# A change to a kernel

A Trainium2 kernel in Tile for eight cores. Each change is traced through the code before it is run; then its result is given, and at the end why.

## The inputs

From the reference program:

~~~python
D_MODEL = 1024
BATCH = 1
SEQ = 512
DEPTH = 1
HEAD_DIM = 64
SWA_HEADS = 8
SWA_KV_HEADS = 2
SWA_GROUP = SWA_HEADS // SWA_KV_HEADS
WINDOW = 128
DIFF_HEADS = 4
DIFF_VDIM = 2 * HEAD_DIM
BLOCK = 128
D_FF = 2816
CONV_WIDTH = 3
RMS_EPS = 1e-6
NEG_INF = -1e30
SWA_Q = SWA_HEADS * HEAD_DIM
SWA_KV = SWA_KV_HEADS * HEAD_DIM
DIFF_QK = DIFF_HEADS * 2 * HEAD_DIM
DIFF_V = DIFF_HEADS * DIFF_VDIM
IN_COLS = SWA_Q + 2 * SWA_KV + 2 * DIFF_QK + DIFF_V + 2 * D_MODEL
kernel_name = "hybrid_swa_sink_diffattn_alibi_convffn_adaln"
_drawn_inputs = setup_float32
def setup_float32(seed: int = 0) -> dict:
    key = jax.random.key(0)
    ks = jax.random.split(key, 20)
    nrm = lambda k, shape, s: jax.random.normal(k, shape, jnp.float32) * s
    D = D_MODEL
    return {
        "x": nrm(ks[0], (BATCH, SEQ, D), 1.0),
        "c": nrm(ks[1], (BATCH, D), 1.0),
        "w_ada": nrm(ks[2], (DEPTH, D, 6 * D), 0.5 * D ** -0.5),
        "b_ada": nrm(ks[3], (DEPTH, 6 * D), 0.02),
        "norm1_g": 1.0 + nrm(ks[4], (DEPTH, D), 0.02),
        "w_in": nrm(ks[5], (DEPTH, D, IN_COLS), D ** -0.5),
        "swa_sinks": nrm(ks[6], (DEPTH, SWA_HEADS), 1.0),
        "diff_lambda": nrm(ks[7], (DEPTH, 4, HEAD_DIM), 0.1),
        "diff_subln_g": 1.0 + nrm(ks[8], (DEPTH, DIFF_VDIM), 0.02),
        "w_branch_swa": nrm(ks[9], (DEPTH, SWA_Q, D), SWA_Q ** -0.5),
        "w_branch_diff": nrm(ks[10], (DEPTH, DIFF_V, D), DIFF_V ** -0.5),
        "w_out": nrm(ks[11], (DEPTH, D, D), D ** -0.5),
        "norm2_g": 1.0 + nrm(ks[12], (DEPTH, D), 0.02),
        "w_up": nrm(ks[13], (DEPTH, D, 2 * D_FF), D ** -0.5),
        "conv_w": nrm(ks[14], (DEPTH, CONV_WIDTH, D_FF), CONV_WIDTH ** -0.5),
        "conv_b": nrm(ks[15], (DEPTH, D_FF), 0.02),
        "w_down": nrm(ks[16], (DEPTH, D_FF, D), D_FF ** -0.5),
        "final_g": 1.0 + nrm(ks[17], (D,), 0.02),
    }
def setup_float32(seed=0):
    import zlib
    import numpy as np
    out = dict(_drawn_inputs(seed))
    spreads = {}
    factors = {'norm1_g': 8.0,
     'swa_sinks': 100.505,
     'diff_lambda': 3.973,
     'diff_subln_g': 27.309,
     'norm2_g': 8.0,
     'conv_b': 22.233,
     'final_g': 24.826}
    for name, (base, spread) in spreads.items():
        noise = np.random.default_rng([zlib.crc32(name.encode()), seed]).standard_normal(out[name].shape)
        drawn = base * np.exp(spread * noise) if base else spread * noise
        out[name] = __import__('jax').numpy.asarray(drawn.astype(out[name].dtype))
    for name, factor in factors.items():
        out[name] = (out[name] * factor).astype(out[name].dtype)
    return out
def setup_inputs():
    return {k: jnp.asarray(v).astype(jnp.bfloat16) for k, v in setup_float32(0).items()}
~~~

## The kernel

This version passes the check below.

~~~python
import ml_dtypes
import numpy as np
from concourse import mybir, bass
import concourse.tile as tile
BF = mybir.dt.bfloat16
F16 = mybir.dt.float16
F32 = mybir.dt.float32
ALU = mybir.AluOpType
ACTF = mybir.ActivationFunctionType
GROUPS = [list(range(8))]
EPS = 1e-6
ALL8 = ("core_a", "core_b", "hbm")
def input_shard_spec():
    return {
        "c": (None, ALL8),
        "w_ada": (None, ALL8, None),
        "norm2_g": (None, ALL8),
        "final_g": (ALL8,),
        "swa_sinks": (None, ("core_b", "hbm")),
        "w_branch_swa": (None, None, ALL8),
        "w_branch_diff": (None, None, ALL8),
        "w_out": (None, None, ALL8),
        "w_down": (None, None, ALL8),
    }
def _neg_bias_tables():
    q = np.arange(128)[:, None]
    swa = np.zeros((8, 128, 2, 384), np.float32)
    dif = np.zeros((8, 128, 512), np.float32)
    for core in range(8):
        p, j = core % 4, core // 4
        delta = 128 * (1 + j) + q - np.arange(384)[None, :]
        for e in range(2):
            slope = 2.0 ** -(2 * p + e + 1)
            swa[core, :, e, :] = np.where((delta >= 0) & (delta < 128), slope * delta, 1e30)
        delta = 128 * (2 + j) + q - np.arange(512)[None, :]
        dif[core] = np.where(delta >= 0, 2.0 ** (-2.0 * (p + 1)) * (delta - 256), 1e30)
    return swa.astype(ml_dtypes.bfloat16), dif.astype(ml_dtypes.bfloat16)
def kernel(tc, ins, outs):
    nc = tc.nc
    swa_np, dif_np = _neg_bias_tables()
    swa_tab = nc.inline_tensor(swa_np.reshape(8, 128, 768), name="swa_tab")
    dif_tab = nc.inline_tensor(dif_np, name="dif_tab")
    id_tab = nc.inline_tensor(np.eye(128, dtype=np.float32), name="id_tab")
    out = outs[0][0]
    pid = nc.sync.partition_id()
    pid_v = nc.vector.partition_id()
    qoff = [nc.vector.snap((pid_v & 4) * 32 + 256 * h) for h in range(2)]
    doff = nc.vector.snap(pid_v * 128)
    pr = pid & 3
    kvg = (pid >> 1) & 1
    w_in = ins["w_in"][0]
    w_ada = ins["w_ada"][0]
    w_up = ins["w_up"][0].rearrange("(k p) c -> p k c", p=128)
    w_in_v = w_in.rearrange("(k p) c -> p k c", p=128)
    x = ins["x"][0]
    with (
        tc.sbuf_pool(name="sb", bufs=1) as sb,
        tc.sbuf_pool(name="wk", bufs=2) as wk,
        tc.psum_pool(name="mm", bufs=3) as pmm,
        tc.psum_pool(name="sc", bufs=3) as psc,
        tc.psum_pool(name="tr", bufs=2) as ptr,
    ):
        T = lambda shape, dt, name: sb.tile(shape, dt, name=name)
        g_mod = T([128, 8, 16], F32, "g_mod")
        g_att = [T([128, 8, 256], F16, f"g_att{i}") for i in range(2)]
        g_mrg = [T([128, 8, 256], F16, f"g_mrg{i}") for i in range(2)]
        g_x1 = [T([128, 8, 256], BF, f"g_x1{i}") for i in range(2)]
        g_xs = [T([128, 8, 2], F32, f"g_xs{i}") for i in range(2)]
        g_act = [[T([128, 8, 256], BF, f"g_act{i}{t}") for t in range(3)] for i in range(2)]
        g_fin = [T([128, 8, 256], BF, f"g_fin{i}") for i in range(2)]
        g_fs = [T([128, 8, 2], F32, f"g_fs{i}") for i in range(2)]
        g_modb = T([128, 8, 24], F32, "g_modb")
        g_modc = T([128, 8, 8], F32, "g_modc")
        shared = [g_mod, g_modb, g_modc, *g_att, *g_mrg, *g_x1, *g_xs, *g_act[0], *g_act[1], *g_fin, *g_fs]
        crow = T([1, 128], BF, "crow")
        rows = T([64, 128], BF, "rows")
        rows2 = T([2, 128], BF, "rows2")
        rowsb = T([4, 384], BF, "rowsb")
        xs = [T([128, 1024], BF, f"x{b}") for b in range(4)]
        wada1 = T([128, 2048], BF, "wada1")
        wada2 = T([128, 4096], BF, "wada2")
        wqa = T([128, 8, 128], BF, "wqa")
        wqd = T([128, 8, 128], BF, "wqd")
        wkd = T([128, 8, 128], BF, "wkd")
        wka = T([128, 8, 2, 64], BF, "wka")
        wv = T([128, 8, 192], BF, "wv")
        wg = T([128, 8, 2, 128], BF, "wg")
        nbs = T([128, 2, 384], BF, "nbs")
        nbd = T([128, 512], BF, "nbd")
        wba = T([128, 4, 128], BF, "wba")
        wbd = T([128, 4, 128], BF, "wbd")
        wo = T([128, 8, 128], BF, "wo")
        wup = T([128, 8, 2, 384], BF, "wup")
        wdn = T([128, 8, 3, 128], BF, "wdn")
        xown = T([128, 4, 128], BF, "xown")
        snk = T([128, 2], BF, "snk")
        lamr = T([128, 4, 64], BF, "lamr")
        fgb = T([128, 128], BF, "fgb")
        idf = T([128, 128], F32, "idf")
        order, queued = [], []
        def after(inst, dep, cls):
            tc.add_manual_dep(
                inst.ins, dep.ins.name, mybir.DependencyInfo(cls, mybir.DependencyReason.DATA), reason="dma pacing")
        def D(o, i, small=False, depth=3):
            inst = nc.sync.dma_start(o, i)
            if order:
                after(inst, order[-1], mybir.DependencyClass.NoSync)
            order.append(inst)
            if not small:
                if len(queued) >= depth:
                    after(inst, queued[-depth], mybir.DependencyClass.Sync)
                queued.append(inst)
            return inst
        DA = nc.scalar.dma_start
        nc.vector.memset(rows[:], 0.0)
        nc.vector.memset(wdn[:, 7, :, :], 0.0)
        ncol = T([128, 4], F32, "ncol")
        nc.vector.memset(ncol[:], -0.5)
        tjunk = T([128, 1], F32, "tjunk")
        nc.scalar.activation(tjunk[:], ncol[:, 0:1], ACTF.Exp)
        D(crow[:], ins["c"][:, :], True)
        D(wada1[:], w_ada[:, 0:2048])
        for b in range(2):
            D(xs[b][:], x[128 * b:128 * b + 128, :])
        DA(idf[:], id_tab[:, :])
        nc.gpsimd.dma_start(rows[0:48, :], ins["b_ada"][0].rearrange("(a b) -> a b", a=48))
        nc.gpsimd.dma_start(rows[48:56, :], ins["norm1_g"][0].rearrange("(a b) -> a b", a=8))
        def load_rest():
            D(wkd[:], w_in_v[:, :, bass.ds(pr * 128 + 1280, 128)])
            for b in range(2, 4):
                D(xs[b][:], x[128 * b:128 * b + 128, :])
            D(rows2[0:1, :], ins["norm2_g"][:, :], True)
            D(rows2[1:2, :], ins["diff_subln_g"][:, :], True)
            D(snk[:], ins["swa_sinks"][:, :].partition_broadcast(128).rearrange("p o c -> p (o c)"), True)
            D(lamr[:], ins["diff_lambda"][0].partition_broadcast(128), True)
            D(wqd[:], w_in_v[:, :, bass.ds(pr * 128 + 768, 128)])
            D(nbd[:], dif_tab[bass.ds(pid, 1), :, :].rearrange("o p c -> (o p) c"))
            D(wv[:, :, 64:192], w_in_v[:, :, bass.ds(pr * 128 + 1792, 128)])
            D(wka[:, :, 0, :], w_in_v[:, :, bass.ds(kvg * 64 + 512, 64)])
            D(wv[:, :, 0:64], w_in_v[:, :, bass.ds(kvg * 64 + 640, 64)])
            D(wqa[:], w_in_v[:, :, bass.ds(pr * 128, 128)])
            D(nbs[:].rearrange("p e c -> p (e c)"), swa_tab[bass.ds(pid, 1), :, :].rearrange("o p c -> (o p) c"))
            for g in range(2):
                D(wg[:, :, g, :], w_in_v[:, :, bass.ds(pid * 128 + 2304 + 1024 * g, 128)])
            D(wada2[:, 0:3072], w_ada[:, 2048:5120])
            D(wba[:], ins["w_branch_swa"][0].rearrange("(k p) c -> p k c", p=128))
            D(wbd[:], ins["w_branch_diff"][0].rearrange("(k p) c -> p k c", p=128))
            D(wo[:], ins["w_out"][0].rearrange("(k p) c -> p k c", p=128))
            uoff = nc.s_assert_within(nc.sync.snap(pid * 384 - (pid >> 2) * ((pid >> 1) & 1) * (pid & 1) * 256), 0, 2432)
            D(rowsb[0:3, :], ins["conv_w"][0][:, bass.ds(uoff, 384)], True)
            D(rowsb[3:4, :], ins["conv_b"][:, bass.ds(uoff, 384)], True)
            wupv = w_up.rearrange("p k (g c) -> p k g c", g=2)
            for g in range(2):
                for k in (0, 4):
                    D(wup[:, k:k + 4, g, :], wupv[:, k:k + 4, g, bass.ds(uoff, 384)], depth=2)
            D(wada2[:, 3072:4096], w_ada[:, 5120:6144], depth=2)
            wd = ins["w_down"][0]
            wdv = wd[0:2688, :].rearrange("(r p t) c -> p r (t c)", r=7, t=3)
            for r, n in ((0, 4), (4, 3)):
                D(wdn[:, r:r + n, :, :].rearrange("p r t c -> p r (t c)"), wdv[:, r:r + n, :], depth=1)
            D(wdn[86:128, 7, :, :].rearrange("p t c -> p (t c)"), wd[2690:2816, :].rearrange("(p t) c -> p (t c)", t=3))
            D(wdn[85:86, 7, 1:3, :].rearrange("p t c -> p (t c)"), wd[2688:2690, :].rearrange("(p t) c -> p (t c)", t=2))
            D(fgb[:], ins["final_g"][:].partition_broadcast(128))
        load_rest()
        idh = T([128, 128], F16, "idh")
        idb = T([128, 128], BF, "idb")
        nc.vector.tensor_copy(idh[:], idf[:])
        nc.vector.tensor_copy(idb[:], idf[:])
        ones = T([128, 128], F16, "ones")
        nc.vector.memset(ones[:], 1.0)
        acth = T([128, 3, 514], F16, "acth")
        def rsqrt_into(dst, ssq, n, w):
            t = wk.tile([128, w], F32, name="rsq_t", bufs=4)
            nc.vector.tensor_scalar(t[:], ssq, 1.0 / n, EPS, op0=ALU.mult, op1=ALU.add)
            nc.gpsimd.tensor_tensor(dst, t[:], ncol[:, 0:w], op=ALU.pow)
        with tc.collective(replica_groups=GROUPS, shared_outs=[t[:] for t in shared], sems=len(shared)) as cc:
            sems = list(cc.sems)
            def send(dst, src):
                s = sems.pop(0)
                inc = cc.remote_dma_broadcast_einops(dst[:], src, remote_sem=s, repeat="R p f -> S p R f")
                cc.wait_inc(s, inc, acquire=[dst[:]])
            def send_sums(dst, ms):
                t = wk.tile([128, 2], F32, name="sums")
                nc.vector.tensor_scalar(t[:], ms, EPS / 8, None, op0=ALU.add)
                send(dst, t[:])
            def total(dst, g):
                nc.vector.tensor_reduce(dst[:], g[:].rearrange("p r b -> p b r"), axis=mybir.AxisListType.X, op=ALU.add)
            first = len(nc.cur_bb.bb.instructions)
            one1 = T([1, 1], BF, "one1")
            nc.vector.memset(one1[:], 1.0)
            ps_c0 = ptr.tile([128, 1], F32, name="tr")
            nc.tensor.matmul(ps_c0[:], crow[:], one1[:], start=True, stop=True)
            th = T([128, 1], F32, "th")
            nc.scalar.activation(th[:], ps_c0[:], ACTF.Tanh, scale=0.5)
            cs = T([128, 1], F32, "cs")
            nc.vector.scalar_tensor_tensor(cs[:], th[:], 1.0, ps_c0[:], op0=ALU.add, op1=ALU.mult)
            cs2 = T([128, 2], BF, "cs2")
            nc.vector.tensor_scalar(cs2[:, 0:1], cs[:], 0.5, None, op0=ALU.mult)
            nc.vector.scalar_tensor_tensor(cs2[:, 1:2], cs[:], 0.5, cs2[:, 0:1], op0=ALU.mult, op1=ALU.subtract)
            def part(w, c0, n, dst):
                ps = ptr.tile([128, n, 2], F32, name="tr")
                for c in range(n):
                    nc.tensor.matmul(ps[:, c, :], w[:, 128 * (c0 + c):128 * (c0 + c) + 128], cs2[:], start=True, stop=True)
                t = T([128, n], F32, f"part{n}")
                nc.vector.tensor_reduce(t[:], ps[:], axis=mybir.AxisListType.X, op=ALU.add)
                send(dst, t[:])
            def whole(dst, g, n, b0):
                t = T([128, n], F32, f"whole{n}")
                nc.vector.tensor_reduce(t[:], g[:].rearrange("p r c -> p c r"), axis=mybir.AxisListType.X, op=ALU.add)
                nc.vector.tensor_tensor(dst, t[:], col[:, b0:b0 + n], op=ALU.add)
            def warm(n, src, width=512):
                for _ in range(n):
                    ps = psc.tile([128, width], F32, name="sc")
                    nc.tensor.matmul(ps[:], src[:, 0:128], src[:, 0:width], start=True, stop=True)
            hT = T([128, 8, 512], F16, "hT")
            hq = T([128, 8, 256], F16, "hq")
            qd_sb = T([128, 256], F16, "qd")
            qa_sb = T([128, 256], F16, "qa")
            kd_sb = T([128, 512], F16, "kd")
            ka_sb = T([128, 512], F16, "ka")
            v_sb = T([128, 4, 192], F16, "v")
            gate = [[T([128, 256], F16, f"gate{i}{g}") for g in range(2)] for i in range(2)]
            sq_junk = T([128, 2, 512], BF, "sqj")
            mod1 = T([128, 16], F32, "mod1")
            G1 = T([128, 8], F32, "G1")
            r1 = T([128, 4], F32, "r1")
            ssq = T([128, 4, 2], F32, "ssq")
            tot = T([128, 4], F32, "tot")
            psts = {}
            def stats_s(b):
                xb = xs[b]
                nc.scalar.activation(sq_junk[:, 0, :], xb[:, 0:512], ACTF.Square, scale=1.0 / 32, accum_out=ssq[:, b, 0:1])
            def stats_v(b):
                xb = xs[b]
                nc.vector.tensor_tensor_reduce(
                    sq_junk[:, 1, :], xb[:, 512:1024], xb[:, 512:1024], 1.0 / 1024, EPS, ALU.mult, ALU.add, ssq[:, b, 1:2])
                nc.vector.tensor_tensor(tot[:, b:b + 1], ssq[:, b, 0:1], ssq[:, b, 1:2], op=ALU.add)
                nc.gpsimd.tensor_tensor(r1[:, b:b + 1], tot[:, b:b + 1], ncol[:, 0:1], op=ALU.pow)
            def turn(b):
                if b % 2 == 0:
                    psts[b // 2] = [ptr.tile([128, 4, 256], F16, name="tr") for _ in range(2)]
                pst = psts[b // 2]
                xr = wk.tile([128, 1024], F16, name="xr")
                nc.vector.tensor_scalar(xr[:], xs[b][:], r1[:, b:b + 1], None, op0=ALU.mult)
                o = 128 * (b % 2)
                for c in range(8):
                    nc.tensor.transpose(pst[c // 4][:, c % 4, o:o + 128], xr[:, 128 * c:128 * c + 128], idh[:])
            def hidden(h, cs):
                for c in cs:
                    o = hT[:, c, 256 * h:256 * h + 256]
                    i = psts[h][c // 4][:, c % 4, :]
                    if c >= 4:
                        nc.scalar.activation(o, i, ACTF.Identity, scale=G1[:, c:c + 1], bias=mod1[:, c:c + 1])
                    else:
                        nc.vector.tensor_scalar(o, i, G1[:, c:c + 1], mod1[:, c:c + 1], op0=ALU.mult, op1=ALU.add)
            def own_cols(h, ks=(0, 4)):
                for k in ks:
                    nc.vector.tensor_copy(hq[:, k:k + 4, 128 * h:128 * h + 128], hT[:, k:k + 4, bass.ds(qoff[h], 128)])
            def proj_kd(h):
                s = slice(256 * h, 256 * h + 256)
                ps = pmm.tile([128, 256], F32, name="mm")
                for k in (0, 4, 1, 5, 2, 6, 3, 7):
                    nc.tensor.matmul(ps[:], wkd[:, k, :], hT[:, k, s], start=(k == 0), stop=(k == 7))
                nc.scalar.copy(kd_sb[:, s], ps[:])
            kas = {}
            def ka_mm(h):
                ps = kas[h] = pmm.tile([128, 256], F32, name="mm")
                for k in range(8):
                    nc.tensor.matmul(ps[:], wka[:, k, :, :], hT[:, k, 256 * h:256 * h + 256], start=(k == 0), stop=(k == 7))
            def ka_copy(h):
                nc.vector.tensor_copy(ka_sb[:, 256 * h:256 * h + 256], kas[h][:])
            def proj_q(dst, w, s):
                ps = pmm.tile([128, s.stop - s.start], F32, name="mm")
                for k in range(8):
                    nc.tensor.matmul(ps[:], w[:, k, :], hq[:, k, s], start=(k == 0), stop=(k == 7))
                nc.scalar.mul(dst[:, s], ps[:], -0.125)
            def proj_v(h, copy, bs=(0, 1)):
                for b in bs:
                    ps = pmm.tile([128, 192], F32, name="mm")
                    for k in range(8):
                        nc.tensor.matmul(
                            ps[:], hT[:, k, 256 * h + 128 * b:256 * h + 128 * b + 128], wv[:, k, :], start=(k == 0), stop=(k == 7))
                    copy(v_sb[:, 2 * h + b, :], ps[:])
            def gates(h, g):
                ps = pmm.tile([128, 256], F32, name="mm")
                for k in range(8):
                    nc.tensor.matmul(ps[:], wg[:, k, g, :], hT[:, k, 256 * h:256 * h + 256], start=(k == 0), stop=(k == 7))
                return lambda: nc.scalar.activation(gate[h][g][:], ps[:], ACTF.Tanh, scale=0.5)
            nsnk = T([128, 2], F32, "nsnk")
            nlam = T([128, 1], F32, "nlam")
            slg = T([128, 1], F32, "slg")
            col2 = T([128, 2], F32, "col2")
            def attention_constants():
                nc.vector.tensor_scalar(nsnk[:], snk[:], -1.0, None, op0=ALU.mult)
                lprod = T([128, 2, 64], F32, "lprod")
                lsum = T([128, 2], F32, "lsum")
                for i in range(2):
                    nc.vector.tensor_tensor_reduce(
                        lprod[:, i, :], lamr[:, 2 * i, :], lamr[:, 2 * i + 1, :], 1.0, 0.0, ALU.mult, ALU.add, lsum[:, i:i + 1])
                lexp = T([128, 2], F32, "lexp")
                nc.scalar.activation(lexp[:], lsum[:], ACTF.Exp)
                nc.vector.scalar_tensor_tensor(nlam[:], lexp[:, 1:2], -0.2, lexp[:, 0:1], op0=ALU.add, op1=ALU.subtract)
            def norm_columns():
                ps_r2 = ptr.tile([128, 2], BF, name="tr")
                nc.tensor.transpose(ps_r2[:], rows2[:], idb[0:2, 0:2])
                nc.vector.tensor_copy(col2[:], ps_r2[:])
                nc.vector.tensor_scalar(slg[:], col2[:, 1:2], 0.8, None, op0=ALU.mult)
            class Attention:
                def __init__(self, h):
                    self.h = h
                    self.ka0, na = (0, 256) if h == 0 else (128, 384)
                    nd = 256 if h == 0 else 512
                    self.nd, self.na = nd, na
                    self.units = [
                        (qd_sb[64 * m:64 * m + 64, 128 * h:128 * h + 128], kd_sb[64 * m:64 * m + 64, 0:nd], nbd[:, 512 - nd:512], 3.0e38, nd)
                        for m in range(2)
                    ] + [
                        (qa_sb[64 * e:64 * e + 64, 128 * h:128 * h + 128], ka_sb[64 * e:64 * e + 64, self.ka0:self.ka0 + na],
                         nbs[:, e, 384 - na:384], nsnk[:, e:e + 1], na)
                        for e in range(2)
                    ]
                    self.pay = T([128, 256], F16, f"attn{h}")
                    self.negm, self.l, self.z, self.es = (
                        wk.tile([128, n], F32, name=i) for i, n in (("negm", 4), ("l", 4), ("z", 4), ("es", 2)))
                    self.P, self.dg, self.ps, self.pt, self.s = {}, {}, {}, {}, {}
                def scores(self, u):
                    q, k, nb, init, n = self.units[u]
                    self.ps[u] = psc.tile([128, n], F32, name="sc")
                    nc.tensor.matmul(self.ps[u][:], q, k, start=True, stop=True)
                def soft_v(self, u):
                    q, k, nb, init, n = self.units[u]
                    s = self.s[u] = wk.tile([128, 512], F32, name="s", bufs=3)
                    negm = self.negm[:, u:u + 1]
                    nc.vector.tensor_tensor_reduce(s[:, 0:n], self.ps[u][:], nb, 1.0, init, ALU.add, ALU.min, negm)
                def soft_s(self, u):
                    n, s, negm = self.units[u][4], self.s[u], self.negm[:, u:u + 1]
                    p = self.P[u] = wk.tile([128, 512], F16, name=f"p{u}")
                    nc.scalar.activation(p[:, 0:n], s[:, 0:n], ACTF.Exp, scale=-1.0, bias=negm, accum_out=self.l[:, u:u + 1])
                    if u >= 2:
                        nc.scalar.activation(self.es[:, u - 2:u - 1], nsnk[:, u - 2:u - 1], ACTF.Exp, scale=-1.0, bias=negm)
                def diag(self, us):
                    z = self.z[:, us[0]:us[-1] + 1]
                    if us[0] == 0:
                        nc.vector.reciprocal(z, self.l[:, 0:2])
                    else:
                        nc.vector.tensor_tensor(z, self.l[:, 2:4], self.es[:], op=ALU.add)
                        nc.vector.reciprocal(z, z)
                    for u in us:
                        d = self.dg[u] = wk.tile([128, 128], F16, name="dg", bufs=6)
                        if u == 1:
                            nc.vector.tensor_scalar(d[:], idh[:], self.z[:, u:u + 1], nlam[:], op0=ALU.mult, op1=ALU.mult)
                        else:
                            nc.vector.tensor_scalar(d[:], idh[:], self.z[:, u:u + 1], None, op0=ALU.mult)
                def turned(self, us, scalar):
                    n = self.nd if us[0] == 0 else self.na
                    ps = psc.tile([128, n // 128, 128], F32, name="sc")
                    for kb in range(n // 128):
                        for i, u in enumerate(us):
                            nc.tensor.matmul(
                                ps[:, kb, :], self.P[u][:, 128 * kb:128 * kb + 128], self.dg[u][:],
                                start=(i == 0), stop=(i == len(us) - 1))
                    pt = self.pt[us[0]] = wk.tile([128, 4, 128], F16, name="pt", bufs=3)
                    (nc.scalar.copy if scalar else nc.vector.tensor_copy)(pt[:, 0:n // 128, :], ps[:])
                def value_d(self):
                    ps, n = ptr.tile([128, 128], F32, name="tr"), self.nd // 128
                    for kb in range(n):
                        nc.tensor.matmul(ps[:], self.pt[0][:, kb, :], v_sb[:, kb, 64:192], start=(kb == 0), stop=(kb == n - 1))
                    osq = wk.tile([128, 128], F32, name="osq")
                    oss = wk.tile([128, 1], F32, name="oss")
                    nc.scalar.activation(osq[:], ps[:], ACTF.Square, accum_out=oss[:])
                    self.od = wk.tile([128, 128], F16, name="od")
                    nc.vector.tensor_copy(self.od[:], ps[:])
                    rr = self.rr = wk.tile([128, 1], F32, name="rr")
                    rsqrt_into(rr[:], oss[:], 128, 1)
                def value_a(self):
                    ps, n = ptr.tile([128, 128], F32, name="tr"), self.na // 128
                    for kb in range(n):
                        for e in range(2):
                            nc.tensor.matmul(
                                ps[64 * e:64 * e + 64, :], v_sb[:, self.ka0 // 128 + kb, 0:64], self.pt[2 + e][:, kb, :],
                                start=(kb == 0), stop=(kb == n - 1))
                    nc.scalar.copy(self.pay[:, 0:128], ps[:])
                def finish_d(self):
                    dr = wk.tile([128, 128], F16, name="dg", bufs=6)
                    nc.vector.tensor_scalar(dr[:], idh[:], self.rr[:], None, op0=ALU.mult)
                    ps = ptr.tile([128, 128], F32, name="tr")
                    nc.tensor.matmul(ps[:], self.od[:], dr[:], start=True, stop=True)
                    nc.vector.tensor_scalar(self.pay[:, 128:256], ps[:], slg[:], None, op0=ALU.mult)
            bps = {}
            def branch_mm(h, g):
                ps = bps[h, g] = pmm.tile([128, 2, 128], F32, name="mm")
                for k in range(4):
                    rhs = g_att[h][:, :, 128 * g:128 * g + 128].rearrange("p (j r) c -> p r j c", j=2)[:, k]
                    nc.tensor.matmul(ps[:], (wba, wbd)[g][:, k, :], rhs, start=(k == 0), stop=(k == 3))
            def branch(h):
                t = []
                for g in range(2):
                    tt = wk.tile([128, 256], F16, name=f"br{g}")
                    nc.vector.scalar_tensor_tensor(
                        tt[:], gate[h][g][:], 1.0, bps[h, g][:].rearrange("p j c -> p (j c)"), op0=ALU.add, op1=ALU.mult)
                    t.append(tt)
                mg = T([128, 256], F16, f"mg{h}")
                nc.vector.tensor_tensor(mg[:], t[0][:], t[1][:], op=ALU.add)
                send(g_mrg[h], mg[:])
            over = T([128, 1], F16, "over")
            nc.vector.memset(over[:], 1.0 / 1024)
            g1h = T([128, 1], F32, "g1h")
            G2 = T([128, 1], F32, "G2")
            cw = T([128, 3, 4], F32, "cw")
            sh2h = T([128, 8], F16, "sh2h")
            upb = T([128, 6], F32, "upb")
            cbp = T([128, 3], F32, "cbp")
            g2b = T([128, 128], F16, "g2b")
            x1T = T([128, 512], BF, "x1T")
            xT = T([128, 512], BF, "xT")
            ops = {}
            def out_mm(h):
                ps = pmm.tile([128, 256], F32, name="mm")
                for k in range(8):
                    nc.tensor.matmul(ps[:], wo[:, k, :], g_mrg[h][:, k, :], start=(k == 0), stop=(k == 7))
                ops[h] = ps
            def out_proj(h):
                s = slice(256 * h, 256 * h + 256)
                ps = ops[h]
                nc.vector.scalar_tensor_tensor(x1T[:, s], ps[:], g1h[:], xT[:, s], op0=ALU.mult, op1=ALU.add)
                pay = T([128, 256], BF, f"x1p{h}")
                nc.scalar.activation(pay[:], x1T[:, s], ACTF.Identity, scale=G2[:])
                send(g_x1[h], pay[:])
                sqs = wk.tile([128, 256], BF, name="x1sqb")
                nc.vector.tensor_tensor(sqs[:], x1T[:, s], x1T[:, s], op=ALU.mult)
                ps_s = ptr.tile([128, 2], F32, name="tr")
                for b in range(2):
                    nc.tensor.matmul(ps_s[:, b:b + 1], sqs[:, 128 * b:128 * b + 128], over[:], start=True, stop=True)
                send_sums(g_xs[h], ps_s[:])
            r2b = [T([128, 256], F16, f"r2b{h}") for h in range(2)]
            h2 = hT[:, :, 0:256].bitcast(BF)
            r2s = {}
            def norm2(h):
                tot = wk.tile([128, 2], F32, name="n2t")
                total(tot, g_xs[h])
                r2s[h] = T([128, 2], F32, f"n2r{h}")
                nc.gpsimd.tensor_tensor(r2s[h][:], tot[:], ncol[:, 0:2], op=ALU.pow)
            def spread(h):
                ps = ptr.tile([128, 256], F32, name="tr")
                for b in range(2):
                    d = wk.tile([128, 128], F16, name="dgf")
                    nc.vector.tensor_scalar(d[:], idh[:], r2s[h][:, b:b + 1], None, op0=ALU.mult)
                    nc.tensor.matmul(ps[:, 128 * b:128 * b + 128], ones[:], d[:], start=True, stop=True)
                nc.scalar.copy(r2b[h][:], ps[:])
            actT = [[T([128, 256], BF, f"act{i}{t}") for t in range(3)] for i in range(2)]
            ups = {}
            def up_mm(h, t, between=None):
                pss = ups[h, t] = []
                for pool, name in ((pmm, "mm"), (psc, "sc")):
                    g = len(pss)
                    if g and between:
                        between()
                    ps = pool.tile([128, 256], F32, name=name)
                    for k in range(8):
                        x = g_x1[0][:, k, :] if h == 0 else h2[:, k, :]
                        nc.tensor.matmul(ps[:], wup[:, k, g, t:384:3], x, start=(k == 0), stop=(k == 7))
                    pss.append(ps)
            c0s, ges, ggs = {}, {}, {}
            def up_a(h, t):
                a = acth[:, t, 256 * h + 2:256 * h + 258]
                if h == 0:
                    nc.vector.tensor_tensor(a, ups[h, t][0][:], r2b[0][:], op=ALU.mult)
                else:
                    nc.scalar.copy(a, ups[h, t][0][:])
            def up_taps(h, t):
                o = 256 * h
                c0s[h, t] = [wk.tile([128, 256], F16, name=n) for n in ("c0", "m0")]
                for i, k in ((0, 2), (1, 0)):
                    nc.scalar.mul(c0s[h, t][i][:], acth[:, t, o + k:o + k + 256], cw[:, t, k:k + 1])
            def up_conv(h, t):
                o = 256 * h
                c1 = wk.tile([128, 256], F16, name="c1")
                nc.vector.scalar_tensor_tensor(
                    c1[:], acth[:, t, o + 1:o + 257], cw[:, t, 1:2], c0s[h, t][0][:], op0=ALU.mult, op1=ALU.add)
                c2 = wk.tile([128, 256], F16, name="c2")
                nc.vector.tensor_tensor(c2[:], c1[:], c0s[h, t][1][:], op=ALU.add)
                ges[h, t] = wk.tile([128, 256], F16, name="ge")
                nc.scalar.activation(ges[h, t][:], c2[:], ACTF.Gelu, bias=cbp[:, t:t + 1])
                ggs[h, t] = ups[h, t][1]
            def up_g(t):
                ggs[0, t] = wk.tile([128, 256], F32, name="gg")
                nc.vector.tensor_tensor(ggs[0, t][:], ups[0, t][1][:], r2b[0][:], op=ALU.mult)
            def up_c(h, t):
                nc.vector.scalar_tensor_tensor(
                    actT[h][t][:], ggs[h, t][:], upb[:, 3 + t:4 + t], ges[h, t][:], op0=ALU.add, op1=ALU.mult)
                send(g_act[h][t], actT[h][t][:])
            def scale_h2(c):
                (nc.vector if c < 6 else nc.gpsimd).tensor_tensor(
                    h2[:, c:c + 2, :], g_x1[1][:, c:c + 2, :],
                    r2b[1][:].unsqueeze(1).broadcast_to([128, 2, 256]), op=ALU.mult)
            dps = {}
            def down_mm(h, t):
                if t == 0:
                    dps[h] = [(pmm, psc)[h].tile([128, 128], F32, name=("mm", "sc")[h]) for _ in range(2)]
                    for b in range(2):
                        o = 256 * h + 128 * b
                        nc.tensor.matmul(dps[h][b][:], x1T[:, o:o + 128], idb[:], start=True, stop=False)
                for b in range(2):
                    for r in range(8):
                        nc.tensor.matmul(
                            dps[h][b][:], g_act[h][t][:, r, 128 * b:128 * b + 128], wdn[:, r, t, :],
                            start=False, stop=(t == 2 and r == 7))
            def down(h):
                pss = dps[h]
                pay = T([128, 256], BF, f"fin{h}")
                junk = wk.tile([128, 128], F32, name="fjunk")
                fss = wk.tile([128, 2], F32, name="fss")
                for b in range(2):
                    nc.scalar.activation(junk[:], pss[b][:], ACTF.Square, scale=1.0 / 32, accum_out=fss[:, b:b + 1])
                    if b == 0:
                        nc.vector.tensor_tensor(pay[:, 0:128], pss[0][:], fgb[:], op=ALU.mult)
                send_sums(g_fs[h], fss[:])
                nc.vector.tensor_tensor(pay[:, 128:256], pss[1][:], fgb[:], op=ALU.mult)
                send(g_fin[h], pay[:])
            def final(h):
                tot = wk.tile([128, 2], F32, name="fnt")
                total(tot, g_fs[h])
                rf = wk.tile([128, 2], F32, name="fnr")
                nc.gpsimd.tensor_tensor(rf[:], tot[:], ncol[:, 0:2], op=ALU.pow)
                for b in range(2):
                    o = wk.tile([128, 8, 128], BF, name="fo", bufs=4)
                    src = g_fin[h][:, :, 128 * b:128 * b + 128]
                    row = 256 * h + 128 * b
                    nc.vector.tensor_scalar(o[:], src, rf[:, b:b + 1], None, op0=ALU.mult)
                    (nc.sync, nc.scalar)[b].dma_start(out[row:row + 128, :], o[:].rearrange("p r c -> p (r c)"))
            def own_x():
                ps = ptr.tile([128, 512], BF, name="tr")
                for b in range(4):
                    nc.vector.tensor_copy(xown[:, b, :], xs[b][:, bass.ds(doff, 128)])
                    nc.tensor.transpose(ps[:, 128 * b:128 * b + 128], xown[:, b, :], idb[:])
                nc.vector.tensor_copy(xT[:], ps[:])
            def second_mod():
                modb = T([128, 3, 8], F32, "modb")
                whole(modb[:].rearrange("p s c -> p (s c)"), g_modb, 24, 16)
                own = T([128, 3], F32, "own")
                nc.vector.tensor_copy(own[:], modb[:, :, bass.ds(pid_v, 1)].rearrange("p s o -> p (s o)"))
                nc.vector.tensor_scalar(g1h[:], own[:, 0:1], 0.5, None, op0=ALU.mult)
                nc.vector.scalar_tensor_tensor(G2[:], own[:, 2:3], 1.0, col2[:, 0:1], op0=ALU.add, op1=ALU.mult)
                nc.vector.tensor_copy(sh2h[:], modb[:, 1, :])
            def third_mod():
                modc = T([128, 8], F32, "modc")
                whole(modc[:], g_modc, 8, 40)
                own2 = T([128, 1], F32, "own2")
                nc.vector.tensor_copy(own2[:], modc[:, bass.ds(pid_v, 1)])
                dgg = T([128, 128], F16, "dgg")
                nc.vector.tensor_scalar(dgg[:], idh[:], own2[:], None, op0=ALU.mult)
                ops["dgg"] = dgg
            def third_mod_spread():
                dgg = ops["dgg"]
                ps = ptr.tile([128, 128], F32, name="tr")
                nc.tensor.matmul(ps[:], ones[:], dgg[:], start=True, stop=True)
                nc.scalar.copy(g2b[:], ps[:])
            def conv_columns():
                ps = ptr.tile([128, 3, 4], BF, name="tr")
                for t in range(3):
                    nc.tensor.transpose(ps[:, t, :], rowsb[:, t:384:3], idb[0:4, 0:4])
                nc.vector.tensor_copy(cw[:], ps[:])
            def up_bias():
                ps = ptr.tile([128, 6], F32, name="tr")
                for g in range(2):
                    for t in range(3):
                        for k in range(8):
                            nc.tensor.matmul(
                                ps[:, 3 * g + t:3 * g + t + 1], wup[:, k, g, t:384:3], sh2h[:, k:k + 1],
                                start=(k == 0), stop=(k == 7))
                ops["upb"] = ps
            def up_bias_done():
                nc.vector.tensor_copy(upb[:], ops["upb"][:])
                nc.vector.tensor_reduce(cbp[:], cw[:, :, 0:3], axis=mybir.AxisListType.X, op=ALU.add)
                nc.vector.tensor_tensor(cbp[:], cbp[:], upb[:, 0:3], op=ALU.mult)
                nc.vector.tensor_tensor(cbp[:], cbp[:], cw[:, :, 3], op=ALU.add)
                nc.vector.tensor_scalar(acth[:, :, 0:2], upb[:, 0:3].unsqueeze(2).broadcast_to([128, 3, 2]), -1.0, None, op0=ALU.mult)
            def gate_down(engine, r, n):
                w = wdn[:, r:r + n, :, :].rearrange("p r t c -> p (r t) c")
                engine.tensor_tensor(w, w, g2b[:].unsqueeze(1).broadcast_to([128, 3 * n, 128]), op=ALU.mult)
            part(wada1, 0, 16, g_mod)
            warm(3, xs[0])
            stats_s(0)
            stats_v(0)
            stats_s(1)
            stats_v(1)
            col = T([128, 64], F32, "col")
            ps_rows = ptr.tile([128, 64], BF, name="tr")
            nc.tensor.transpose(ps_rows[:], rows[:], idb[0:64, 0:64])
            warm(1, xs[0])
            nc.scalar.copy(col[:], ps_rows[:])
            turn(0)
            turn(1)
            stats_s(2)
            whole(mod1[:], g_mod, 16, 0)
            nc.vector.scalar_tensor_tensor(G1[:], mod1[:, 8:16], 1.0, col[:, 48:56], op0=ALU.add, op1=ALU.mult)
            warm(2, xs[0])
            hidden(0, (0, 4, 1, 5))
            stats_v(2)
            stats_s(3)
            hidden(0, (2, 6, 3, 7))
            proj_kd(0)
            stats_v(3)
            own_cols(0)
            warm(1, xs[0])
            proj_q(qd_sb, wqd, slice(0, 128))
            turn(2)
            a0, a1 = Attention(0), Attention(1)
            a0.scores(0)
            a0.scores(1)
            turn(3)
            a0.soft_v(0)
            a0.soft_v(1)
            hidden(1, range(8))
            warm(1, xs[0])
            attention_constants()
            norm_columns()
            nc.vector.tensor_copy(wka[:, :, 1, :], wka[:, :, 0, :])
            own_cols(1)
            a0.soft_s(0)
            a0.soft_s(1)
            proj_kd(1)
            a0.diag((0, 1))
            proj_q(qd_sb, wqd, slice(128, 256))
            a0.turned((0, 1), False)
            a1.scores(0)
            a1.scores(1)
            a1.soft_v(0)
            a1.soft_s(0)
            proj_q(qa_sb, wqa, slice(0, 256))
            a1.soft_v(1)
            a1.soft_s(1)
            ka_mm(0)
            ka_copy(0)
            a0.scores(2)
            a0.scores(3)
            a0.soft_v(2)
            a0.soft_v(3)
            a0.soft_s(2)
            a0.soft_s(3)
            a1.diag((0, 1))
            proj_v(0, nc.vector.tensor_copy)
            a1.turned((0, 1), True)
            a0.value_d()
            ka_mm(1)
            a0.diag((2, 3))
            a0.turned((2,), False)
            a0.turned((3,), True)
            ka_copy(1)
            proj_v(1, nc.scalar.copy, (0,))
            a0.value_a()
            a0.finish_d()
            send(g_att[0], a0.pay[:])
            a1.scores(2)
            a1.scores(3)
            a1.soft_v(2)
            a1.soft_v(3)
            proj_v(1, nc.scalar.copy, (1,))
            a1.soft_s(2)
            a1.soft_s(3)
            part(wada2, 0, 24, g_modb)
            a1.value_d()
            gate00 = gates(0, 0)
            gate01 = gates(0, 1)
            a1.diag((2, 3))
            a1.turned((2,), False)
            a1.turned((3,), True)
            gate00()
            gate10 = gates(1, 0)
            a1.value_a()
            a1.finish_d()
            send(g_att[1], a1.pay[:])
            gate01()
            gate10()
            own_x()
            conv_columns()
            second_mod()
            branch_mm(0, 0)
            branch_mm(0, 1)
            branch(0)
            gates(1, 1)()
            gjunk = T([128, 1], F32, "gjunk")
            nc.scalar.activation(gjunk[:], gate[1][1][:, 0:1], ACTF.Gelu)
            part(wada2, 24, 8, g_modc)
            branch_mm(1, 0)
            branch_mm(1, 1)
            branch(1)
            up_bias()
            out_mm(0)
            third_mod()
            third_mod_spread()
            warm(2, xs[0])
            out_proj(0)
            gate_down(nc.vector, 4, 2)
            gate_down(nc.vector, 6, 2)
            out_mm(1)
            for r in range(4):
                gate_down(nc.gpsimd, r, 1)
            warm(2, xs[0])
            out_proj(1)
            warm(2, xs[0])
            norm2(0)
            up_bias_done()
            up_mm(0, 0)
            spread(0)
            up_mm(0, 1)
            norm2(1)
            up_a(0, 0)
            up_taps(0, 0)
            spread(1)
            up_mm(0, 2)
            up_a(0, 1)
            up_conv(0, 0)
            up_g(0)
            up_taps(0, 1)
            scale_h2(0)
            scale_h2(6)
            up_c(0, 0)
            scale_h2(2)
            scale_h2(4)
            up_mm(1, 0)
            up_conv(0, 1)
            up_g(1)
            up_a(0, 2)
            up_taps(0, 2)
            up_c(0, 1)
            up_mm(1, 1)
            up_a(1, 0)
            up_taps(1, 0)
            up_conv(0, 2)
            up_g(2)
            up_mm(1, 2)
            up_a(1, 1)
            up_conv(1, 0)
            up_c(0, 2)
            up_taps(1, 1)
            up_conv(1, 1)
            up_c(1, 0)
            for t in range(3):
                down_mm(0, t)
            up_a(1, 2)
            up_taps(1, 2)
            up_c(1, 1)
            up_conv(1, 2)
            up_c(1, 2)
            down(0)
            for t in range(3):
                down_mm(1, t)
            down(1)
            final(0)
            final(1)
        last = {}
        for inst in nc.cur_bb.bb.instructions[first:]:
            e = inst.engine
            if e not in (mybir.EngineType.PE, mybir.EngineType.DVE, mybir.EngineType.Activation):
                continue
            if e in last:
                tc.add_manual_dep(
                    inst, last[e].name,
                    mybir.DependencyInfo(mybir.DependencyClass.NoSync, mybir.DependencyReason.DATA), reason="program order")
            last[e] = inst
~~~

## The check

Each version is built for the chip and then run in the instruction-level simulator with its race detector on. The run must end, and the outputs must be finite and agree with the reference within bounds. A version can fail by a data race, a semaphore race, a deadlock, NaN or inf, wrong values, a read of memory that it has not written, or a refusal by the build. The simulator fills memory that was never written with NaN and refuses most reads of bytes that still belong to an earlier tile. Tile gives a tile its slot at its first write; tiles of one tag take their slots in the order in which the code first writes them, while other ready work may be reordered; a deadlock over slots is found when the kernel is built.

## Change 1, to the kernel above

~~~diff
--- before.py
+++ after.py
@@ -116,19 +116,20 @@
         nc.vector.memset(wdn[:, 7, :, :], 0.0)
         ncol = T([128, 4], F32, "ncol")
         nc.vector.memset(ncol[:], -0.5)
+        epsc = T([128, 1], F32, "epsc")
+        nc.vector.memset(epsc[:], EPS)
         tjunk = T([128, 1], F32, "tjunk")
         nc.scalar.activation(tjunk[:], ncol[:, 0:1], ACTF.Exp)
-        D(crow[:], ins["c"][:, :], True)
+        DA(crow[:], ins["c"][:, :])
+        D(xs[0][:], x[0:128, :])
         D(wada1[:], w_ada[:, 0:2048])
-        for b in range(2):
+        for b in range(1, 4):
             D(xs[b][:], x[128 * b:128 * b + 128, :])
         DA(idf[:], id_tab[:, :])
         nc.gpsimd.dma_start(rows[0:48, :], ins["b_ada"][0].rearrange("(a b) -> a b", a=48))
         nc.gpsimd.dma_start(rows[48:56, :], ins["norm1_g"][0].rearrange("(a b) -> a b", a=8))
         def load_rest():
             D(wkd[:], w_in_v[:, :, bass.ds(pr * 128 + 1280, 128)])
-            for b in range(2, 4):
-                D(xs[b][:], x[128 * b:128 * b + 128, :])
             D(rows2[0:1, :], ins["norm2_g"][:, :], True)
             D(rows2[1:2, :], ins["diff_subln_g"][:, :], True)
             D(snk[:], ins["swa_sinks"][:, :].partition_broadcast(128).rearrange("p o c -> p (o c)"), True)
@@ -186,6 +187,7 @@
             def total(dst, g):
                 nc.vector.tensor_reduce(dst[:], g[:].rearrange("p r b -> p b r"), axis=mybir.AxisListType.X, op=ALU.add)
             first = len(nc.cur_bb.bb.instructions)
+            ids = [i for i in nc.cur_bb.bb.instructions if i.engine == mybir.EngineType.DVE and "TensorLoad" in type(i).__name__]
             one1 = T([1, 1], BF, "one1")
             nc.vector.memset(one1[:], 1.0)
             ps_c0 = ptr.tile([128, 1], F32, name="tr")
@@ -227,6 +229,12 @@
             ssq = T([128, 4, 2], F32, "ssq")
             tot = T([128, 4], F32, "tot")
             psts = {}
+            def stats_all(b):
+                tot_b = tot[:, b:b + 1]
+                nc.scalar.activation(
+                    sq_junk[:].rearrange("p a c -> p (a c)"), xs[b][:], ACTF.Square, scale=1.0 / 32, accum_out=ssq[:, b, 0:1])
+                nc.gpsimd.tensor_tensor(tot_b, ssq[:, b, 0:1], epsc[:], op=ALU.add)
+                nc.gpsimd.tensor_tensor(r1[:, b:b + 1], tot_b, ncol[:, 0:1], op=ALU.pow)
             def stats_s(b):
                 xb = xs[b]
                 nc.scalar.activation(sq_junk[:, 0, :], xb[:, 0:512], ACTF.Square, scale=1.0 / 32, accum_out=ssq[:, b, 0:1])
@@ -517,17 +525,17 @@
                 send_sums(g_fs[h], fss[:])
                 nc.vector.tensor_tensor(pay[:, 128:256], pss[1][:], fgb[:], op=ALU.mult)
                 send(g_fin[h], pay[:])
-            def final(h):
+            rfs = {}
+            def final_r(h):
                 tot = wk.tile([128, 2], F32, name="fnt")
                 total(tot, g_fs[h])
-                rf = wk.tile([128, 2], F32, name="fnr")
-                nc.gpsimd.tensor_tensor(rf[:], tot[:], ncol[:, 0:2], op=ALU.pow)
-                for b in range(2):
-                    o = wk.tile([128, 8, 128], BF, name="fo", bufs=4)
-                    src = g_fin[h][:, :, 128 * b:128 * b + 128]
-                    row = 256 * h + 128 * b
-                    nc.vector.tensor_scalar(o[:], src, rf[:, b:b + 1], None, op0=ALU.mult)
-                    (nc.sync, nc.scalar)[b].dma_start(out[row:row + 128, :], o[:].rearrange("p r c -> p (r c)"))
+                rfs[h] = wk.tile([128, 2], F32, name="fnr")
+                nc.gpsimd.tensor_tensor(rfs[h][:], tot[:], ncol[:, 0:2], op=ALU.pow)
+            def final(h, b):
+                o = wk.tile([128, 8, 128], BF, name="fo", bufs=4)
+                row = 256 * h + 128 * b
+                nc.vector.tensor_scalar(o[:], g_fin[h][:, :, 128 * b:128 * b + 128], rfs[h][:, b:b + 1], None, op0=ALU.mult)
+                (nc.sync, nc.scalar)[b].dma_start(out[row:row + 128, :], o[:].rearrange("p r c -> p (r c)"))
             def own_x():
                 ps = ptr.tile([128, 512], BF, name="tr")
                 for b in range(4):
@@ -578,31 +586,28 @@
             def gate_down(engine, r, n):
                 w = wdn[:, r:r + n, :, :].rearrange("p r t c -> p (r t) c")
                 engine.tensor_tensor(w, w, g2b[:].unsqueeze(1).broadcast_to([128, 3 * n, 128]), op=ALU.mult)
-            part(wada1, 0, 16, g_mod)
-            warm(3, xs[0])
             stats_s(0)
             stats_v(0)
+            part(wada1, 0, 16, g_mod)
+            warm(2, xs[0])
             stats_s(1)
             stats_v(1)
+            turn(0)
             col = T([128, 64], F32, "col")
-            ps_rows = ptr.tile([128, 64], BF, name="tr")
+            ps_rows = psc.tile([128, 64], BF, name="sc")
             nc.tensor.transpose(ps_rows[:], rows[:], idb[0:64, 0:64])
             warm(1, xs[0])
             nc.scalar.copy(col[:], ps_rows[:])
-            turn(0)
             turn(1)
-            stats_s(2)
+            stats_all(2)
+            stats_s(3)
             whole(mod1[:], g_mod, 16, 0)
             nc.vector.scalar_tensor_tensor(G1[:], mod1[:, 8:16], 1.0, col[:, 48:56], op0=ALU.add, op1=ALU.mult)
-            warm(2, xs[0])
-            hidden(0, (0, 4, 1, 5))
-            stats_v(2)
-            stats_s(3)
-            hidden(0, (2, 6, 3, 7))
+            warm(1, xs[0])
+            hidden(0, (0, 4, 1, 5, 2, 6, 3, 7))
             proj_kd(0)
+            own_cols(0)
             stats_v(3)
-            own_cols(0)
-            warm(1, xs[0])
             proj_q(qd_sb, wqd, slice(0, 128))
             turn(2)
             a0, a1 = Attention(0), Attention(1)
@@ -747,9 +752,13 @@
             for t in range(3):
                 down_mm(1, t)
             down(1)
-            final(0)
-            final(1)
-        last = {}
+            final_r(0)
+            final(0, 0)
+            final_r(1)
+            final(0, 1)
+            final(1, 0)
+            final(1, 1)
+        last = {mybir.EngineType.DVE: ids[-1]}
         for inst in nc.cur_bb.bb.instructions[first:]:
             e = inst.engine
             if e not in (mybir.EngineType.PE, mybir.EngineType.DVE, mybir.EngineType.Activation):
~~~

### Trace

1. The hunks in order.
   - Setup: new tile `epsc` [128,1] F32, memset to EPS. `crow` moves to the ACT DMA queue, `xs[0]` loads before `wada1`, and `xs[1..3]` follow it. The loads of `xs[2]`, `xs[3]` leave `load_rest`.
   - `ids`: a list of earlier DVE instructions whose type name contains "TensorLoad".
   - `stats_all(b)`: one ACT square over 1024 columns into all of `sq_junk`, a GpSimd add of `epsc`, and a GpSimd pow.
   - `final` is split into `final_r(h)` and `final(h, b)`, with tags "fnt", "fnr" and "fo".
   - Program head: `stats_*(0)` go before `part`, `turn(0)` before `ps_rows`, and `ps_rows` goes from pool `ptr` tag "tr" to `psc` tag "sc". `stats_all(2)` replaces `stats_s(2)`/`stats_v(2)`, `own_cols(0)` goes ahead of `stats_v(3)`, and `warm` counts fall.
   - Tail: the new calls, and `last` is seeded with `ids[-1]`.

2. Who fills the moved inputs? `xs[0]` comes from `D(xs[0][:], x[0:128, :])`, and `range(1, 4)` gives rows 128, 256 and 384 for `xs[1]`, `xs[2]`, `xs[3]`. All four are filled once, before any trace of `stats_*`. `crow` is filled by `DA(crow[:], ...)` and read by the `ps_c0` matmul; Tile's access history ties that read to the DMA.

3. Can the pacing edges form a cycle? `queued` becomes xs0, wada1, xs1, xs2, xs3, wkd. With depth 3, xs2 waits on xs0, xs3 on wada1, and wkd on xs1. Each edge points backwards. `order` now starts empty at xs0, so `if order:` skips the first edge. `crow` and `idf` on ACT sit outside the chain, and nothing before them on ACT except `tjunk` waits, on the `ncol` memset.

4. Is `epsc` written before use and legal? `nc.vector.memset(epsc[:], EPS)` is traced before `stats_all`. All operands of the GpSimd add are F32 [128,1] in SBUF, so the Trainium skill's ban on PSUM for GpSimd is not touched. The tile adds four bytes per partition before padding, so no space sum is needed.

5. Is the value of `stats_all` the same? Old: the ACT half sums (x/32)² over 512 columns, and the DVE half sums x²/1024 over the rest starting at EPS, giving mean + EPS. New: (x/32)² summed over 1024 columns is the mean, then + EPS, then pow −0.5. They agree. `sq_junk` [128,2,512] viewed as "p (a c)" is 1024 wide, matching `xs[b]`. `ssq[:, 2, 1:2]` is now never written; the only reader of that second column is `stats_v(b)`, called for b = 0, 1, 3, each of which writes its own entry first.

6. Could `sq_junk` or `tot` race? `stats_all(2)` on ACT overwrites half 1, last written by DVE in `stats_v(1)`; `stats_v(3)` then overwrites half 1 on DVE. Both are WAW pairs on one tile, which Tile orders with semaphores. DVE reaches `stats_v(3)` after `hidden(0)`; ACT's `stats_all(2)` and `stats_s(3)` depend on nothing later on DVE. The GpSimd add and pow on `tot` touch the same partitions with the same split; Tile orders that pair too. The Trainium skill's hazard concerns partitions written by a different core.

7. Do the "tr" slots (2) deadlock? First writes run: ps_c0 in slot 0; `part` in slot 1; psts[0][0] needs ps_c0 released, whose readers are `th` and `cs`, both earlier than `part`. psts[0][1] needs the `part` tile released, read by DVE's `tensor_reduce`, which precedes the DVE `turn(0)` op. Then psts[1][0] and [1] at `turn(2)` need `hidden(0)` complete: four chunks on DVE and four on ACT, all before `turn(2)` in program order. PE at `turn(2)` has issued `proj_kd(0)` and `proj_q`, which need only `hidden(0)` and `own_cols(0)`. With ps_rows gone from this tag there is one claimant fewer.

8. Does ps_rows block the "sc" tag (3 slots)? `warm(2)` takes slots 0 and 1, ps_rows slot 2, `warm(1)` slot 0, and the later `warm(1)` the next free one. Warm tiles have no readers and release at their matmul. ps_rows releases after `nc.scalar.copy(col[:], ps_rows[:])`; ACT before that copy holds `stats_s(0)` and `stats_s(1)`, which need only x. `scores(0)` and `scores(1)` come much later. The tile is [128,64] BF, as its transposed input is, and is smaller than one bank.

9. Is the head free of a cross-engine cycle? DVE: cs2, `stats_v(0)`, part reduce, `stats_v(1)`, xr(0), xr(1), `whole`, G1, hidden. PE: part matmuls, warm, transposes of turn(0), ps_rows, warm, turn(1). xr(0) needs `r1[:,0]` from a GpSimd pow fed by `stats_v(0)`. `G1` needs `col` from ACT, which needs ps_rows on PE, which needs xr(0), all earlier. `whole(mod1)` waits on g_mod from all cores; each core's send needs its own `part`. No arrow returns. `xr` has two buffers: xr(2) waits for the transposes of `turn(0)`, already issued.

10. Are `r1[:,2]` and `r1[:,3]` ready for `turn(2)` and `turn(3)`? The first is written by `stats_all(2)`, the second by `stats_v(3)`, both traced before the reading `tensor_scalar`. `own_cols(0)` ahead of `stats_v(3)` reads only `hT` columns of half 0, written by `hidden(0, ...)`, whose tuple covers 0 to 7.

11. Do the semaphores still pair with sends? `sems.pop(0)` follows call order; the send sequence begins with g_mod and no send is moved or dropped. The split of `final` contains no send.

12. Does `final` read the right thing? `rfs[0]` and `rfs[1]` take the two "fnr" buffers; neither is recycled. Four "fo" tiles meet `bufs=4`. Rows are 0, 128, 256, 384. DVE reaches `final_r(1)` before `final(0, 1)`, so it waits for g_fs[1], sent in `down(1)` before either; this is delay only.

13. Is `ids[-1]` sound? The list is taken at `first`, so its members precede every chained instruction, and the new NoSync edge, from the `one1` memset to the load, points backwards. An empty list would raise an IndexError. `pid_v = nc.vector.partition_id()` is the DVE source that could supply the entry; the class name it emits is not printed, so the point rests on an unseen line and carries a residual risk only.

14. Weighing: no race, cycle, unwritten read or changed value was found. The riskiest new access is the full-width `sq_junk` write in `stats_all(2)` between two DVE writes, closed by Tile's tracking of that single tile; next is the tag move of ps_rows, closed by the `col` copy. The forecast is a pass, with the name test on `ids` as the remaining doubt.

Verdict before the run: it passes the check (chance of passing: 85 in 100).

### Result

The version passed the check.

## Why change 1 passed

A near version deadlocked:

~~~text
concourse.bass_interp.DeadlockException: Deadlock detected!
Tile tr_359 (needed by I-360, InstMatmult from kernel.py::598) is waiting for a slot of tag 'tr' (without tag= or offset=, a tile's tag is its name) of pool 'tr' (bufs=2); all of that tag's slots are held by tr_346, tr_347.
If the tiles on a line above must be live at the same time, raise bufs= for their tag or give some of them another tag.
Core 0, ins I-362, InstMatmult from kernel.py::216 deadlocked waiting for instruction I-360, InstMatmult from kernel.py::598 to start in instruction I-362
[cut]
~~~

From that version to this one:

~~~diff
--- before.py
+++ after.py
@@ -595,5 +595,5 @@
             turn(0)
             col = T([128, 64], F32, "col")
-            ps_rows = ptr.tile([128, 64], BF, name="tr")
+            ps_rows = psc.tile([128, 64], BF, name="sc")
             nc.tensor.transpose(ps_rows[:], rows[:], idb[0:64, 0:64])
             warm(1, xs[0])
~~~

The place that could break is `ps_rows`, now written after `turn(0)`. `turn(0)` writes both `psts[0]` tiles, `[ptr.tile([128, 4, 256], F16, name="tr") for _ in range(2)]`, and pool `tr` has `bufs=2`. They are read by `hidden(0, ...)`, so their slots stay held until then. `hidden` needs `G1` and `mod1`. Both depend on `col`: `whole` adds `col[:, b0:b0 + n]` and `G1` multiplies by `col[:, 48:56]`. `col` is copied from `ps_rows`. A `ps_rows` in tag "tr" would therefore wait for slots that only its own result can release.

The near version's message shows that. `tr_359`, needed by I-360, waits while `tr_346` and `tr_347` hold both slots. The hunk header puts the blamed matmult, `kernel.py::598`, on `nc.tensor.transpose(ps_rows[:], rows[:], idb[0:64, 0:64])`. The two holders are likely the `psts[0]` pair. I-362 merely waits behind it in PE order and is likely the `warm` matmul.

`ps_rows = psc.tile([128, 64], BF, name="sc")` breaks the loop. Its tag has three slots, and the `warm` tiles ahead of it have no readers.

The starting kernel kept `ps_rows` in "tr" safely because it was written before `turn(0)`, and the copy to `col` released it without needing `hidden`. The rule comes from the message and from the code's slot counts.

On a chip. No chip run of this version is shown, and a pass in the simulator leaves that open.

The trace in hindsight. Steps 7 to 9 hold the parts: two "tr" slots, `psts[0]` held until `hidden`, and `G1` fed through `col` by `ps_rows`. They were not joined. Step 7 says only "one claimant fewer", without seeing that this claimant would have deadlocked.

Step 14 is right that the `col` copy closes the risk of the new tag, since it releases the "sc" slot, but it does not see that leaving "tr" is what avoids the deadlock.

Step 7 is false in "need only `hidden(0)` and `own_cols(0)`": `proj_kd` and `proj_q` also need `wkd` and `wqd`.

Step 8 leaves out ACT's `th`, also ahead of the copy, which needs `crow` through `ps_c0`.

Step 13 rested on an unprinted class name; the pass settles that `ids` was not empty.

To carry over. When a PSUM tile's first write moves behind tiles that hold every slot of its tag, check whether the readers that release those slots depend on that tile's own result.
